# A change to a kernel

A Trainium2 kernel in raw Bass. Each change is traced through the code before it is run; then its result is given, and at the end why.

## The inputs

From the reference program:

~~~python
D_MODEL = 1024
BATCH = 1
SEQ = 256
DEPTH = 2
GRID_W = 64
CTX_LEN = 256
HEAD_DIM = 64
A_HEADS = (D_MODEL // HEAD_DIM) // 2
A_KV_HEADS = 2
A_WIDTH = A_HEADS * HEAD_DIM
B_HEADS = (D_MODEL // HEAD_DIM) // 2
B_WIDTH = B_HEADS * HEAD_DIM
DECAY_LORA = 64
ICLR_LORA = 64
GATE_LORA = 128
C_HEADS = D_MODEL // HEAD_DIM
C_KV_HEADS = 4
C_WIDTH = C_HEADS * HEAD_DIM
WINDOW = 128
Q_BLOCK = 128
D_FF = 2816
N_MOD = 9
ROPE_THETA = 10000.0
EPS = 1e-6
GN_EPS = 64e-5
NEG_BIG = -1e30
A_COLS = A_WIDTH + 2 * A_KV_HEADS * HEAD_DIM
A_SPLITS = (A_WIDTH, A_WIDTH + A_KV_HEADS * HEAD_DIM)
RWKV_COLS = 3 * B_WIDTH + 2 * DECAY_LORA + 2 * ICLR_LORA + GATE_LORA
RWKV_SPLITS = (B_WIDTH, 2 * B_WIDTH, 3 * B_WIDTH, 3 * B_WIDTH + 2 * DECAY_LORA,
               3 * B_WIDTH + 2 * DECAY_LORA + 2 * ICLR_LORA)
EVEN_COLS = A_COLS + RWKV_COLS
ODD_COLS = C_WIDTH + 2 * C_KV_HEADS * HEAD_DIM
ODD_SPLITS = (C_WIDTH, C_WIDTH + C_KV_HEADS * HEAD_DIM)
ATTN_QBLOCK = 128
def setup_inputs(seed=0):
    out = dict(first_inputs(seed))
    for name, value in second_inputs(seed + 1).items():
        if name != "x":
            out[name + "_2"] = value
    return out
def setup_inputs(seed=0):
    import zlib
    import numpy as np
    out = dict(_drawn_inputs(seed))
    spreads = {}
    factors = {'q_gain': 8.0,
     'k_gain': 8.0,
     'rwkv_w2': 4.206,
     'rwkv_k_k': 6.811,
     'rwkv_k_a': 4.948,
     'rwkv_gn_w': 8.0,
     'rwkv_gn_b': 8.0,
     'sink': 8.0,
     'l0_norm_2': 5.519,
     'l0_b_mod_2': 3.897,
     'l0_mla_q_norm_2': 8.0,
     'l0_mla_w_uq_2': 4.408,
     'l0_mla_kv_norm_2': 8.0,
     'l0_mlstm_conv_b_2': 64.0,
     'l0_mlstm_b_i_2': 63.922,
     'l0_mlstm_norm_2': 6.803,
     'l1_norm_2': 3.949,
     'l1_b_mod_2': 4.035,
     'l1_gla_norm_2': 8.0,
     'l1_na_rpb_2': 8.0}
    for name, (base, spread) in spreads.items():
        noise = np.random.default_rng([zlib.crc32(name.encode()), seed]).standard_normal(out[name].shape)
        drawn = base * np.exp(spread * noise) if base else spread * noise
        out[name] = __import__('jax').numpy.asarray(drawn.astype(out[name].dtype))
    for name, factor in factors.items():
        out[name] = (out[name] * factor).astype(out[name].dtype)
    return out
~~~

## The kernel

This version passes the check below. Parts that the changes do not touch are left out, as marked.

~~~python
from contextlib import ExitStack
import numpy as np
import concourse.bass as bass
from concourse import mybir
F32 = mybir.dt.float32
F32R = mybir.dt.float32r
I32 = mybir.dt.int32
ALU = mybir.AluOpType
ACT = mybir.ActivationFunctionType
AX = mybir.AxisListType
P = 128
D = 1024
KT = D // P
TC = 256
T = 2 * TC
TT = T // P
DFF = 2816
FT = DFF // P
GRID_W = 64
HD = 64
EPS, GN_EPS = 1e-6, 64e-5
NEG = -1e30
DECAY_C = float(np.exp(-0.5))
RING = 4
OUT_PARTS = (8, 7, 7)
# ... lines 26 to 29 left out
CTX, LAT, ALL = (0, TC), (TC, T), (0, T)
# ... lines 31 to 38 left out
TABLES = [("reset", T), ("ident64", HD), ("wmask", 2 * P), ("cosme", TC), ("sinme", TC), ("cosmo", TC), ("sinmo", TC), ("cosmk", TC),
          ("sinmk", TC)]
SMALL = [("w2", 512), ("a2", 512), ("g2", 512), ("wg", 256)]
def offsets(table):
    at, out = 0, {}
    for name, n in table:
        out[name] = (at, n)
        at += n
    return out, at
MOD_BATCHES = [(0, 16), (16, 60), (60, 80), (80, 124), (124, 144), (144, 188), (188, 192)]
LN_EXP = "natural_log_exp_and_others"
# ... lines 50 to 61 left out
SLABS = [("mods", MOD_BATCHES[0][1]), ffn_stage(0), ("even_in", 21), ("even_out", KT), ffn_stage(1), ffn_stage(2),
         ("odd_in", 12), ("odd_out", KT), ffn_stage(3), ("l0_in", 30), ("mla_up", 6), ("l0_out", KT), ("l1_in", 29),
         ("l1_out", KT)]
SLAB_AT, N_SLABS = offsets(SLABS)
MULTIPLIED = []
for stage, n in SLABS:
    MULTIPLIED += [(f"ffn_in{stage[-1]}", IN_SLABS), (f"ffn_out{stage[-1]}", OUT_SLABS)] if stage.startswith("ffn") else [(stage, n)]
DONE_AT, _ = offsets(MULTIPLIED)
# ... lines 70 to 76 stand in the diff
GAIN_NORMS = [("fgain", 0, 6), ("fn", 4, 9)]
FFN_BATCHES = (1, 3, 5)
FFNS = [(ALL, 2 * KT), (ALL, 8 * KT), (ALL, 72 + 2 * KT), (LAT, 72 + 8 * KT)]
LINEARS = [("even_in", 21, 1), ("odd_in", 12, 4), ("l0_in", 30, 6), ("l1_in", 29, 7)]
LINEAR_RUNS = [[(13, ALL), (3, ALL), (3, ALL), (2, ALL)], [(8, LAT), (4, ALL)], [(30, ALL)], [(1, ALL), (4, ALL), (4, ALL), (4, LAT), (8, ALL), (8, LAT)]]
# ... lines 82 to 92 left out
def linear_copies_before(p, who):
    return 2 + sum((n + 1 - who) // 2 for _, n, _ in LINEARS[:p])
# ... lines 95 to 103 left out
    return sum(len(attention_pairs(which)) for which in ATTENTIONS[:a])
def build(nc, xin, ctx2, condrows, stream_k, stream_f, vecs, consts, tables, small, nabias, out):
    VO, NV = offsets(VECS)
    CO, NCST = offsets(CONSTS)
    TO, _ = offsets(TABLES)
    SO, NS = offsets(SMALL)
    with ExitStack() as ctx:
        def sb(name, shape):
            return ctx.enter_context(nc.sbuf_tensor(name, shape, F32))
        def sem(name):
            return ctx.enter_context(nc.semaphore(name))
        X = sb("residual_stream", [P, KT, T])
        with ExitStack() as shared:
            H_HI = shared.enter_context(nc.sbuf_tensor("input_hi", [P, KT, T], F32R))
            HID = shared.enter_context(nc.sbuf_tensor("hidden_hi_lo", [P, 44, T], F32R))
            shared.enter_context(nc.sbuf_tensor("hidden_work", [P, 6, T], F32))
            H_LO = shared.enter_context(nc.sbuf_tensor("input_lo", [P, KT, T], F32R))
            SPLIT = shared.enter_context(nc.sbuf_tensor("weights_hi_lo", [P, 2, 2, D], F32R))
# ... lines 122 to 125 left out
        ring = sb("weight_ring", [P, RING, D])
# ... lines 127 to 129 left out
        MODS = sb("modulation", [P, 192, 2])
# ... lines 131 to 136 left out
        banks = ctx.enter_context(nc.psum_tensor("bank", [P, 8, 512], F32))
        pb = [banks[:, i, :] for i in range(8)]
# ... lines 139 to 148 left out
        def TAB(name, i=0, n=None):
            first = {"cosme": "cosme", "sinme": "cosme", "cosmo": "cosme", "sinmo": "cosme", "cosmk": "cosme",
# ... lines 151 to 164 left out
        def segments(cols):
            return [(s, a, b) for s, (a, b) in enumerate((CTX, LAT)) if a >= cols[0] and b <= cols[1]]
# ... lines 167 to 173 left out
        slot_full = [sem(f"slot_full{i}") for i in range(RING)]
        slab_done = sem("slab_multiplied")
# ... lines 176 to 180 left out
        hi_ready = sem("weights_hi_ready")
        split_ready = sem("weights_lo_ready")
        first_ready = sem("first_weights_lo_ready")
        tables_loaded = sem("tables_loaded")
        squared = sem("tile_squared")
        squares_added = sem("squares_of_tiles_added")
        summed = sem("squares_summed")
# ... lines 188 to 194 stand in the diff
        hidden_hi = sem("hidden_tile_hi_ready")
        hidden_split = sem("hidden_tile_lo_ready")
        ffn_added = sem("ffn_tile_added")
        mixer_added = sem("mixer_tile_added")
# ... lines 199 to 209 left out
        mixer_ready = sem("mixer_output_ready")
        def take(pe, n, i=None, per=0):
# ... lines 212 to 241 stand in the diff
            act.wait_ge(vectors_loaded, 16)
            act.wait_ge(prepared, 1)
# ... lines 244 to 247 left out
            act.activation(EXTRA[:, :, :], EXTRA[:, :, :], ACT.Silu).then_inc(cond_ready, 1)
        def inputs_scalar(act):
# ... lines 250 to 256 stand in the diff
            dve.memset(epsb[:, 0:1], EPS)
            dve.memset(epsb[:, 1:2], HD * EPS)
# ... lines 259 to 267 left out
        def counted(i, c, step):
            return c if i is None else i * step + c
# ... lines 270 to 274 left out
        def mod_place(dve, lo, i=None):
            o = VO["bmod0"][0] + lo
            at = slice(lo, lo + 4) if i is None else bass.ds(i * 4 + lo, 4)
            bias = vec[:, o:o + 4] if i is None else vec[:, bass.ds(i * 4 + o, 4)]
# ... lines 279 to 282 left out
        def first_mods_tensor(pe):
            pe.wait_ge(columns_ready, 1)
            for n in range(FIRST_MODS):
# ... lines 286 to 295 left out
                mm.then_inc(slab_done, 1)
# ... lines 297 to 303 left out
        def first_mods_scalar(act):
            for u in range(FIRST_MODS // UNIT):
                act.wait_ge(slab_done, UNIT * (u + 1))
                if u:
                    act.wait_ge(mod_turned, u)
                act.activation(MOD_ROWS, pb[MOD_BANK][:, 0:TC], ACT.Copy).then_inc(mod_copied, 1)
# ... lines 310 to 314 left out
        def mods_vector(dve, b):
            lo, hi = MOD_BATCHES[b]
            dve.drain()
            for q in range(lo // KT, hi // KT):
                group = MODS[:, q * KT:(q + 1) * KT, :]
                if q in MOD_SCALES:
                    dve.tensor_scalar(group, group, 1.0, None, ALU.add)
                    if MOD_SCALES[q] is not None:
                        dve.drain()
                        dve.tensor_tensor(group, group, along(V(MOD_SCALES[q], 0, KT), 2), ALU.mult)
                if q in MOD_HALF_GATES:
# ... lines 326 to 337 stand in the diff
            act.activation(WORK[:, 0, a:b], pb[bank][:, a:b], ACT.Ln, bias=epsb[:, 0:1], scale=1.0 / D)
            act.drain()
            act.activation(pb[bank + 1][:, a:b], WORK[:, 0, a:b], ACT.Exp, scale=-0.5).then_inc(rooted, 1)
        NORMED = WORK[:, 12:20, :]
# ... lines 342 to 360 stand in the diff
            for kt in range(1, KT - 1):
                pool.wait_ge(squared, place * KT + kt + 1)
                pool.tensor_tensor(SQ[:, 0, a:b], SQ[:, 0, a:b], SQ[:, kt, a:b], ALU.add)
                pool.drain()
            pool.drain().then_inc(squares_added, 1)
        def sum_squares(pe, cols, bank, place):
            a, b = cols
            added = place in ADDED_PLACES
            if added:
                pe.wait_ge(squares_added, ADDED_PLACES.index(place) + 1)
                pe.matmul(pb[bank][:, a:b], V("ones", 0, P), SQ[:, 0, a:b], start=True, stop=False)
            for kt in range(KT - 1 if added else 0, KT):
                pe.wait_ge(squared, place * KT + kt + 1)
                mm = pe.matmul(pb[bank][:, a:b], V("ones", 0, P), SQ[:, kt, a:b], start=kt == 0, stop=kt == KT - 1)
# ... lines 375 to 411 stand in the diff
                                         in1=pb[bank + 1][:, a:b], op0=ALU.mult, op1=ALU.mult).then_inc(scaled, 1)
        def linear_tensor(pe, p, between=None):
# ... lines 414 to 450 stand in the diff
                run += steps
            if beside is not None:
                for _ in beside:
                    pass
        def linear_out(at, i, a, b):
            return BIG[:, at, a:b] if i is None else BIG[:, bass.ds(i * 4 + at, 1), a:b].rearrange("p o t -> p (o t)")
        def linear_scalar(act, p, beside=None):
            stage, n, _ = LINEARS[p]
            n0, p0 = SLAB_AT[stage][0], DONE_AT[stage][0]
# ... lines 460 to 466 stand in the diff
                                   scale=linear_scale(p, m)).then_inc(copied[0], 1)
            linear_steps(act, p, step, beside)
        def linear_vector(dve, p, beside=None):
            stage, n, _ = LINEARS[p]
# ... lines 471 to 477 stand in the diff
                    out = linear_out(linear_place(p, m), i, a, b)
                    if linear_scale(p, m) == 1.0:
                        dve.tensor_copy(out, pb[m % 4][:, a:b]).then_inc(copied[1], 1)
                    else:
                        dve.tensor_scalar(out, pb[m % 4][:, a:b], linear_scale(p, m), None, ALU.mult).then_inc(copied[1], 1)
            linear_steps(dve, p, step, beside)
        def all_copied(eng, p, who):
            eng.wait_ge(copied[who], linear_copies_before(p + 1, who))
        def add_tile(dve, cols, x, gate, bank, added):
            for s, p, q in segments(cols):
# ... lines 488 to 490 left out
        OUT_HI, OUT_LO = HID[:, 0:KT, :], HID[:, KT:2 * KT, :]
# ... lines 492 to 501 stand in the diff
                            pe.wait_ge(mixer_split, r * KT + n + 1)
                        mm = split_product(pe, pb[k][:, a:b], k, kt, OUT_HI[:, kt, a:b], OUT_LO[:, kt, a:b], n == 0,
                                           n == KT - 1)
                    mm.then_inc(slab_done, 1)
# ... lines 506 to 518 stand in the diff
            n0, p0, s0 = SLAB_AT[stage][0], DONE_AT[stage][0], SPLIT_AT[stage][0]
            for n, kt in enumerate(MIXER_ORDER[r]):
                dve.wait_ge(mixer_hi, r * KT + n + 1)
                dve.tensor_tensor(OUT_LO[:, kt, a:b], H[:, kt, a:b], OUT_HI[:, kt, a:b].bitcast(F32), ALU.subtract)\
                   .then_inc(mixer_split, 1)
            for m in range(KT):
                if m + 2 < KT:
                    split_lo(dve, m, n0 + m + 2, s0 + m + 3)
                dve.wait_ge(slab_done, p0 + m + 1)
                add_tile(dve, cols, X[:, m, :], MODS[:, gate + m, :], pb[m % 4], mixer_added)
        HIDDEN, GATE = WORK[:, 17:19, :], WORK[:, 19, :]
# ... lines 530 to 553 stand in the diff
                    pe.wait_ge(ffn_added, i * 4 + (f * KT + k + 1))
# ... lines 555 to 561 stand in the diff
                            mm = split_product(pe, pb[4 + k][:, a:b], s, q, HID[:, t, a:b], HID[:, FT + t, a:b], t == 0,
                                               t == FT - 1)
                            t += 1
                        mm.then_inc(slab_done, 1)
        def out_slabs(f):
            n0 = SLAB_AT[f"ffn{f}"][0]
            return [(n0 + ffn_slab(f, IN_SLABS + s), OUT_PARTS[s % len(OUT_PARTS)] * P) for s in range(OUT_SLABS)]
        def hidden_tile(t, i, a, b):
            return HID[:, t, a:b] if i is None else HID[:, bass.ds(i * 2 + t, 1), a:b].rearrange("p o t -> p (o t)")
        def ffn_scalar(act, f):
# ... lines 572 to 584 stand in the diff
                        act.activation(hidden_tile(t + j, i, a, b), HIDDEN[:, j, a:b], ACT.Copy).then_inc(hidden_hi, 1)
                    else:
                        act.wait_ge(hidden, counted(i, 1 + f * FT + t + j + 1, 2))
                        act.activation(GATE[:, a:b], pb[2 * j][:, a:b], ACT.Silu).then_inc(gated, 1)
# ... lines 589 to 604 stand in the diff
                        dve.drain()
# ... lines 606 to 614 stand in the diff
                        dve.tensor_tensor(hidden_tile(FT + t + j, i, a, b), HIDDEN[:, j, a:b],
                                          hidden_tile(t + j, i, a, b).bitcast(F32), ALU.subtract).then_inc(hidden_split, 1)
                    if mods_beside(f):
                        mod_product(dve, n + 2 * k + 3, k, i, 8)
                if mods_beside(f):
                    mod_place(dve, MOD_BATCHES[FFN_BATCHES[f]][0] + 2 * t, i)
# ... lines 621 to 623 left out
            lo, hi = MOD_BATCHES[FFN_BATCHES[f] + 1] if mods_beside(f) else (0, 0)
            if mods_beside(f):
                mods_vector(dve, FFN_BATCHES[f])
            for s in range(2, len(slabs) + 2):
# ... lines 628 to 636 left out
                if (s - 1) % len(OUT_PARTS) == 0:
                    kt = (s - 1) // len(OUT_PARTS) - 1
                    dve.wait_ge(slab_done, p1 + s - 1)
# ... lines 640 to 643 left out
                    ins.then_inc(ffn_added, 1)
# ... lines 645 to 665 left out
        def attend_tensor(pe, a):
# ... lines 667 to 673 left out
            for it in range(n + 3):
                if it < n:
# ... lines 676 to 679 left out
                    for b in range(2):
                        q, k, _ = attention_operands(which, t, b, qt)
# ... lines 682 to 705 left out
        def attend_vector(dve, a):
# ... lines 707 to 713 left out
            for it in range(n + 4):
                if it < n:
# ... lines 716 to 723 left out
                    if which == "na":
                        bias = WORK[:, 0:8, :].rearrange("p a (b k) -> p (a b) k", k=TC)[:, 2 * it:2 * it + 2, :]
# ... lines 726 to 764 left out
        def attend_scalar(act, a):
# ... lines 766 to 768 left out
            for it in range(n + 2):
                if it < n:
# ... lines 771 to 776 left out
                    if which == "odd":
                        first = 0 if qt == 3 else 1
                        act.activation(st[:, 2 + first:4, :], st[:, first:2, :], ACT.Exp)
                    for b in range(2):
                        ins = act.activation(PROBS[it % 2][:, b, 0:nk], pb[2 * (it % 2) + b][:, 0:nk], ACT.Exp,
                                             bias=st[:, 0, b:b + 1], accum_out=st[:, 4, b:b + 1])
# ... lines 783 to 881 left out
        def mla_heads_scalar(act):
# ... lines 883 to 885 left out
            for i in range(5):
                act.activation(WORK[:, i, :], BIG[:, i, :], ACT.Square).then_inc(qk_squared, 1)
# ... lines 888 to 895 left out
            for h in range(8):
                act.wait_ge(slab_done, UPD + h // 2 + 1)
                act.activation(WORK[:, h, :], pb[h][:, :], ACT.Copy, scale=96 ** -0.5).then_inc(q_copied, 1)
            act.wait_ge(slab_done, UPD + 5)
            for t in range(4):
                act.activation(WORK[0:HD, 8 + t, :], pb[t][0:HD, :], ACT.Copy)
                act.activation(EXTRA[HD:P, t, :], pb[t][HD:P, :], ACT.Copy).then_inc(k_copied, 1)
# ... lines 903 to 907 left out
            for t in range(4):
                act.activation(WORK[HD:P, 8 + t, :], BIG[HD:P, 29, :], ACT.Copy).then_inc(rope_spread, 1)
        def mla_heads_tensor(pe):
# ... lines 911 to 914 left out
            for i in range(5):
                bank, first, last = (0, 0, 2) if i < 3 else (1, 3, 4)
# ... lines 917 to 922 left out
            for n in range(4):
# ... lines 924 to 933 left out
                mm.then_inc(slab_done, 1)
            for n in range(2):
# ... lines 936 to 941 left out
                mm.then_inc(slab_done, 1)
# ... lines 943 to 948 left out
        def mla_heads_vector(dve):
# ... lines 950 to 954 left out
            dve.wait_ge(slab_done, UPD + 6)
# ... lines 956 to 962 left out
            dve.drain().then_inc(mq_rotated, 1)
# ... lines 964 to 970 stand in the diff
            all_copied(pe, 3, 1)
# ... lines 972 to 1004 left out
        FACTORS = [[WORK[:, 12 + i, :] for i in range(3)], [SPARE[:, i, :] for i in range(3)]]
# ... lines 1006 to 1015 left out
        kk_squared, kk_summed, kk_rooted, kk_ready = (sem(f"removal_key_{x}") for x in ("squared", "summed", "rms", "ready"))
# ... lines 1017 to 1023 left out
        x_ready, x_copied = sem("off_block_product_ready"), sem("off_block_product_copied")
# ... lines 1025 to 1033 left out
        def wkv_ahead_vector(dve):
            for i in range(15):
                dve.drain()
                if i % 2 == 0:
                    dve.wait_ge(copied[0], linear_copies_before(0, 0) + i // 2 + 1)
# ... lines 1039 to 1166 left out
            def turn(n, i, bank):
                for tt in range(TT):
                    mm = pe.transpose(pb[bank][:, tok(tt)], FACTORS[n % 2][i][:, tok(tt)], C("ident"))
                mm.then_inc(factors_turned, 1)
# ... lines 1171 to 1528 left out
        ACOL, EMCOL = (WORK[:, 10, i * TT * ROWS:(i + 1) * TT * ROWS].rearrange("p (t r) -> p t r", r=ROWS) for i in range(2))
# ... lines 1530 to 1762 left out
        out_squared, out_summed, out_rooted = (sem(f"readout_{x}") for x in ("squared", "summed", "rms_ready"))
# ... lines 1764 to 1909 left out
        def gla_tensor(pe):
# ... lines 1911 to 1941 left out
            def mix(g):
                early, late = (2, 3) if g < 2 else (3, 2)
# ... lines 1944 to 2021 left out
        def _(pe):
# ... lines 2023 to 2060 left out
            gain_norm_tensor(pe, 1)
        @block.vector
# ... lines 2063 to 2098 stand in the diff
            gla_vector(dve)
            readout_vector(dve, 1)
# ... lines 2101 to 2103 left out
        def _(act):
# ... lines 2105 to 2143 left out
        def load_table(pool, first, last, stage):
            a, b = TO[first][0], sum(TO[last])
            pool.wait_ge(slab_done, sum(DONE_AT[stage]))
            pool.dma_start(SPARE[:, :, :].rearrange("p a t -> p (a t)")[:, 3 * T:3 * T + b - a], tables[:, a:b])\
                .then_inc(tables_loaded, 16)
        @block.gpsimd
        def _(pool):
# ... lines 2151 to 2161 stand in the diff
            wkv_gpsimd(pool)
            first_splits_gpsimd(pool, "even_out")
            pool.wait_ge(mixer_ready, KT)
# ... lines 2165 to 2190 stand in the diff
        @block.sync
        def _(sp):
            sp.dma_start(vec[:, :], vecs).then_inc(vectors_loaded, 16)
            sp.dma_start(X[:, :, :], xin).then_inc(x_loaded, 16)
            def last_read(n):
                stage = [name for name, (at, _) in SLAB_AT.items() if at <= n][-1]
                q = n - SLAB_AT[stage][0]
                if stage.startswith("ffn"):
                    f = int(stage[-1])
                    slabs = [ffn_slab(f, s) for s in range(IN_SLABS + OUT_SLABS)]
                    each = 2 if mods_beside(f) else 1
# ... lines 2202 to 2215 stand in the diff
                    left, count, step = last_read(n - RING)
                    sp.wait_ge(left, count if i is None else i * step + count)
                sp.dma_start(ring[:, n % RING, 0:src.shape[-1]], src).then_inc(slot_full[n % RING], 16)
            row = 0
            for stage, count in SLABS:
                n = SLAB_AT[stage][0]
                first, looped = min(count, RING if n == 0 else 2 * RING), count
# ... lines 2223 to 2227 left out
                turns = (looped - first) // RING
# ... lines 2229 to 2246 left out
            sp.dma_start(out, X[:, :, TC:T]).then_inc(stored, 16)
# ... lines 2248 to 2292 left out
def lay_out(a):
# ... lines 2294 to 2305 left out
    def ffn(f, w_in, w_out):
        w_in = tiled(w_in.reshape(D, 2, FT, P).transpose(0, 2, 1, 3).reshape(D, 2 * DFF))
        slabs = [w_in[:2]]
        if mods_beside(f):
            lo, hi = MOD_BATCHES[2 * f + 1][0], MOD_BATCHES[2 * f + 2][1]
# ... lines 2311 to 2340 left out
        cols = np.concatenate([q, none(32)] if h % 2 == 0 else [q[64:], none(32), q[:64]])
# ... lines 2342 to 2376 left out
    bias = a["l1_na_rpb_2"][:, k // GRID_W - q // GRID_W + 7, np.clip(k % GRID_W - q % GRID_W + 15, 0, 30)]
    start = np.clip(q % GRID_W - 8, 0, GRID_W - 16)
    inside = (k % GRID_W >= start) & (k % GRID_W < start + 16)
    bias = np.where(inside, bias, np.float32(NEG))
    bias = np.stack([bias[2 * t + b, (qt - 2) * P:(qt - 1) * P] for t, qt in attention_pairs("na") for b in range(2)], 1)
# ... lines 2382 to 2401 left out
~~~

## The check

Each version is built for the chip and then run in the instruction-level simulator with its race detector on. The run must end, and the outputs must be finite and agree with the reference within bounds. A version can fail by a data race, a semaphore race, a deadlock, NaN or inf, wrong values, a read of memory that it has not written, or a refusal by the build. The simulator fills memory that was never written with NaN and refuses most reads of bytes that still belong to an earlier tile. The race detector takes semaphore waits and drains, with what follows from them, as order. Queue order serves between TensorE's matmuls and transposes, except in the row-tile case below; on another engine it does not order a compute instruction's write after an earlier compute instruction's read, whatever the distance. It also counts as data races, when nothing orders them, two engines on one PSUM bank and 32-partition quadrant, reads included; two matmuls from different row tiles of one tiling mode into one bank and quadrant; and two Pool instructions in which different Q7 cores both read or both write the same 16 partitions, the cores being counted from each operand's start partition. A wait on an engine's compute instruction covers its earlier compute instructions. Most reads of SBUF or PSUM bytes last written under another tensor's name are refused, padding included.

## Change 1, to the kernel above

~~~diff
--- before.py
+++ after.py
@@ -70,7 +70,11 @@
 SPLIT_AT, _ = offsets([(stage, n) for stage, (_, n) in DONE_AT.items()
                        if not stage.startswith(("mods", "mla_up"))])
 FIRST_SPLITS = [stage for stage in SPLIT_AT if not stage.startswith("ffn_out")]
-VECTOR_SPLIT_AT, _ = offsets([(stage, n - 2 if stage in FIRST_SPLITS else n) for stage, (_, n) in SPLIT_AT.items()])
+def gpsimd_splits(stage):
+    return 0 if stage.startswith("ffn_out") else 2 if stage.endswith("_out") else 1
+FIRST_AT, _ = offsets([(stage, gpsimd_splits(stage)) for stage in FIRST_SPLITS])
+VECTOR_SPLIT_AT, _ = offsets([(stage, n - gpsimd_splits(stage)) for stage, (_, n) in SPLIT_AT.items()])
+EARLY = -1
 NORMS = [(ALL, 0, KT, 0, 0), (ALL, 3 * KT, 4 * KT, 0, 1), (ALL, 6 * KT, 7 * KT, 4, 2),
          (ALL, 72, 72 + KT, 0, 3), (ALL, 72 + 3 * KT, 72 + 4 * KT, 0, 4), (LAT, 72 + 6 * KT, 72 + 7 * KT, 4, 5),
          (ALL, 144, 144 + KT, 2, 7), (ALL, 168, 168 + KT, 4, 8)]
@@ -188,7 +192,7 @@
         rooted = sem("rms_ready")
         scaled = sem("tile_scaled")
         modulated = sem("tile_modulated")
-        input_split = sem("tile_split")
+        input_split = [sem("tile_split_by_vector"), sem("tile_split_by_gpsimd")]
         copied = [sem("tile_copied_by_scalar"), sem("tile_copied_by_vector")]
         gated = sem("gate_tile_silu")
         hidden = sem("hidden_tile_ready")
@@ -212,30 +216,47 @@
             full = 16 * (n // RING + 1)
             pe.wait_ge(slot_full[n % RING], full if i is None else i * (16 * per // RING) + full)
             return ring[:, n % RING, :]
+        EARLY_SPLIT = HID[:, 36:40, :].rearrange("p (h a) t -> p h (a t)", h=2)
+        def split_place(place):
+            return EARLY_SPLIT if place == EARLY else SPLIT[:, place % 2, :, :]
         def split_hi(act, place, n, words=D, i=None, per=0):
             w = take(act, n, i, per)
-            act.activation(SPLIT[:, place % 2, 0, 0:words], w[:, 0:words], ACT.Copy).then_inc(hi_ready, 1)
+            act.activation(split_place(place)[:, 0, 0:words], w[:, 0:words], ACT.Copy).then_inc(hi_ready, 1)
         def split_lo(eng, place, n, count, words=D, ready=split_ready):
             eng.wait_ge(hi_ready, count)
-            eng.tensor_tensor(SPLIT[:, place % 2, 1, 0:words], ring[:, n % RING, 0:words],
-                              SPLIT[:, place % 2, 0, 0:words].bitcast(F32), ALU.subtract).then_inc(ready, 1)
+            eng.tensor_tensor(split_place(place)[:, 1, 0:words], ring[:, n % RING, 0:words],
+                              split_place(place)[:, 0, 0:words].bitcast(F32), ALU.subtract).then_inc(ready, 1)
         def first_slab(stage, k):
             return SLAB_AT["ffn" + stage[-1] if stage.startswith("ffn") else stage][0] + k
-        def first_splits_scalar(act, stage):
+        def first_split_scalar(act, stage, k):
             names = list(SPLIT_AT)
             if stage != names[0]:
-                last = names[names.index(stage) - 1]
-                act.wait_ge(slab_done, sum(DONE_AT[last]))
-            for k in range(2):
-                split_hi(act, k, first_slab(stage, k))
+                at, n = DONE_AT[names[names.index(stage) - 1]]
+                act.wait_ge(slab_done, at + n - 1 if k == 0 and n % 2 == 0 else at + n)
+            split_hi(act, EARLY if k == 2 else k, first_slab(stage, k))
         def first_splits_gpsimd(pool, stage):
-            for k in range(2):
+            for k in range(gpsimd_splits(stage)):
                 split_lo(pool, k, first_slab(stage, k), SPLIT_AT[stage][0] + k + 1, D, first_ready)
+        def first_splits_vector(dve, stage):
+            for k in (1, 2):
+                split_lo(dve, EARLY if k == 2 else k, first_slab(stage, k), SPLIT_AT[stage][0] + k + 1)
+        def wait_input(pe, norm, kt):
+            pe.wait_ge(input_split[kt % 2], norm * KT // 2 + kt // 2 + 1)
+        def first_products(pe, stage, norm, cols):
+            a, b = cols
+            pe.wait_ge(first_ready, FIRST_AT[stage][0] + 1)
+            pe.wait_ge(split_ready, VECTOR_SPLIT_AT[stage][0] + 1)
+            for kt in range(KT):
+                wait_input(pe, norm, kt)
+                for m in range(2):
+                    mm = split_product(pe, pb[m][:, a:b], m, kt, H_HI[:, kt, a:b], H_LO[:, kt, a:b], kt == 0, kt == KT - 1)
+                    if kt == KT - 1:
+                        mm.then_inc(slab_done, 1)
         def split_product(pe, out, place, q, x_hi, x_lo, first, last):
-            w = slice(q * P, (q + 1) * P)
-            pe.matmul(out, SPLIT[:, place % 2, 0, w], x_hi, start=first, stop=False)
-            pe.matmul(out, SPLIT[:, place % 2, 0, w], x_lo, start=False, stop=False)
-            return pe.matmul(out, SPLIT[:, place % 2, 1, w], x_hi, start=False, stop=last)
+            w, weights = slice(q * P, (q + 1) * P), split_place(place)
+            pe.matmul(out, weights[:, 0, w], x_hi, start=first, stop=False)
+            pe.matmul(out, weights[:, 0, w], x_lo, start=False, stop=False)
+            return pe.matmul(out, weights[:, 1, w], x_hi, start=False, stop=last)
         def setup_scalar(act):
             act.sem_inc(copied[0], 2)
             act.sem_inc(gated, 2)
@@ -250,7 +271,6 @@
             act.wait_ge(x_loaded, 16)
         def setup_vector(dve):
             dve.sem_inc(copied[1], 2)
-            dve.sem_inc(split_ready, 2)
             dve.sem_inc(hidden, 2)
             dve.sem_inc(ffn_added, 4)
             dve.sem_inc(mixer_added, 4)
@@ -326,12 +346,25 @@
                     dve.tensor_scalar(group, group, 0.5, None, ALU.mult)
             dve.drain().then_inc(mods_ready, 1)
         SQ = WORK[:, 20:28, :]
-        def square_tiles(act, cols, x_ready, x0):
+        def square_tile(act, cols, kt, x_ready, x0):
             a, b = cols
-            for kt in range(KT):
-                if x_ready is not None:
-                    act.wait_ge(x_ready, x0 + kt)
-                act.activation(SQ[:, kt, a:b], X[:, kt, a:b], ACT.Square).then_inc(squared, 1)
+            if x_ready is not None:
+                act.wait_ge(x_ready, x0 + kt)
+            act.activation(SQ[:, kt, a:b], X[:, kt, a:b], ACT.Square).then_inc(squared, 1)
+        def last_squares(act, cols, x_ready, x0, stage):
+            early = KT - 1 if x_ready is ffn_added else 5
+            for kt in range(early, KT - 2):
+                square_tile(act, cols, kt, x_ready, x0)
+            if stage is not None:
+                first_split_scalar(act, stage, 0)
+            if early < KT - 1:
+                square_tile(act, cols, KT - 2, x_ready, x0)
+            act.preload_act_table_set(LN_EXP)
+            if stage is not None:
+                first_split_scalar(act, stage, 1)
+            square_tile(act, cols, KT - 1, x_ready, x0)
+            if stage is not None:
+                first_split_scalar(act, stage, 2)
         def root(act, cols, bank, place):
             a, b = cols
             act.wait_ge(summed, place + 1)
@@ -342,19 +375,31 @@
         def norm_scalar(act, n, stage, x_ready=None, x0=0):
             cols, shift, scale, bank, place = NORMS[n]
             a, b = cols
-            act.preload_act_table_set(LN_EXP)
-            square_tiles(act, cols, x_ready, x0)
+            if n in (0, 6):
+                act.preload_act_table_set(LN_EXP)
+                for kt in range(KT):
+                    square_tile(act, cols, kt, x_ready, x0)
+            else:
+                last_squares(act, cols, x_ready, x0, stage)
             root(act, cols, bank, place)
             if n == 0:
                 first_mods_scalar(act)
-            first_splits_scalar(act, stage)
+                for k in range(3):
+                    first_split_scalar(act, stage, k)
             act.wait_ge(mods_ready, (1, 2, 3, 4, 4, 5, 6, 6)[n])
             for kt in range(KT):
                 act.wait_ge(scaled, place * KT + kt + 1)
-                for s, p, q in segments(cols):
-                    ins = act.activation(H_HI[:, kt, p:q], NORMED[:, kt, p:q], ACT.Identity,
-                                         bias=MODS[:, shift + kt, s:s + 1])
-                ins.then_inc(modulated, 1)
+                if kt % 2:
+                    for s, p, q in segments(cols):
+                        act.activation(NORMED[:, kt, p:q], NORMED[:, kt, p:q], ACT.Identity,
+                                       bias=MODS[:, shift + kt, s:s + 1])
+                    act.drain()
+                    act.activation(H_HI[:, kt, a:b], NORMED[:, kt, a:b], ACT.Copy).then_inc(modulated, 1)
+                else:
+                    for s, p, q in segments(cols):
+                        ins = act.activation(H_HI[:, kt, p:q], NORMED[:, kt, p:q], ACT.Identity,
+                                             bias=MODS[:, shift + kt, s:s + 1])
+                    ins.then_inc(modulated, 1)
         ADDED_PLACES = [place for place in range(len(NORMS) + len(GAIN_NORMS)) if place not in (0, 7)]
         def add_squares_gpsimd(pool, cols, place):
             a, b = cols
@@ -375,37 +420,46 @@
             mm.then_inc(summed, 1)
         def norm_tensor(pe, n):
             sum_squares(pe, NORMS[n][0], NORMS[n][3], NORMS[n][4])
-        def norm_vector(dve, n):
+        def norm_vector(dve, n, stage):
             cols, shift, scale, bank, place = NORMS[n]
             a, b = cols
             if n == 0:
                 first_mods_vector(dve)
+            if n != 6:
+                first_splits_vector(dve, stage)
             dve.wait_ge(rooted, place + 1)
-            for kt in range(KT + 2):
+            for kt in range(KT + 1):
                 if kt < KT:
                     for s, p, q in segments(cols):
                         ins = dve.scalar_tensor_tensor(out=NORMED[:, kt, p:q], in0=X[:, kt, p:q],
                                                        scalar=MODS[:, scale + kt, s:s + 1], in1=pb[bank + 1][:, p:q],
                                                        op0=ALU.mult, op1=ALU.mult)
                     ins.then_inc(scaled, 1)
-                if kt >= 2:
-                    lo = kt - 2
+                if kt % 2:
+                    lo = kt - 1
                     dve.wait_ge(modulated, n * KT + lo + 1)
                     for s, p, q in segments(cols):
                         ins = dve.scalar_tensor_tensor(out=H_LO[:, lo, p:q], in0=NORMED[:, lo, p:q],
                                                        scalar=MODS[:, shift + lo, s:s + 1],
                                                        in1=H_HI[:, lo, p:q].bitcast(F32), op0=ALU.add, op1=ALU.subtract)
-                    ins.then_inc(input_split, 1)
+                    ins.then_inc(input_split[0], 1)
+        def norm_gpsimd(pool, n):
+            a, b = NORMS[n][0]
+            for kt in range(1, KT, 2):
+                pool.wait_ge(modulated, n * KT + kt + 1)
+                pool.tensor_tensor(H_LO[:, kt, a:b], NORMED[:, kt, a:b], H_HI[:, kt, a:b].bitcast(F32), ALU.subtract)\
+                    .then_inc(input_split[1], 1)
         def gain_norm_scalar(act, g, x_ready, x0):
             _, bank, place = GAIN_NORMS[g]
-            act.preload_act_table_set(LN_EXP)
-            square_tiles(act, LAT, x_ready, x0)
+            last_squares(act, LAT, x_ready, x0, None if g else "l0_in")
             root(act, LAT, bank, place)
         def gain_norm_tensor(pe, g):
             sum_squares(pe, LAT, *GAIN_NORMS[g][1:])
         def gain_norm_vector(dve, g):
             gain, bank, place = GAIN_NORMS[g]
             a, b = LAT
+            if g == 0:
+                first_splits_vector(dve, "l0_in")
             dve.wait_ge(rooted, place + 1)
             for kt in range(KT):
                 dve.scalar_tensor_tensor(out=X[:, kt, a:b], in0=X[:, kt, a:b], scalar=V(gain, kt),
@@ -414,37 +468,48 @@
             stage, n, norm = LINEARS[p]
             def product(m, i, cols):
                 a, b = cols
-                c = VECTOR_SPLIT_AT[stage][0] + m + 1
+                c = VECTOR_SPLIT_AT[stage][0] + m
                 pe.wait_ge(split_ready, c if i is None else i * 4 + c)
                 c = linear_copies_before(p, m % 2) - 2 + m // 2 + 1
                 pe.wait_ge(copied[m % 2], c if i is None else i * 2 + c)
                 for kt in range(KT):
-                    if m == 0:
-                        pe.wait_ge(input_split, norm * KT + kt + 1)
-                    mm = split_product(pe, pb[m % 4][:, a:b], m, kt, H_HI[:, kt, a:b], H_LO[:, kt, a:b], kt == 0,
-                                       kt == KT - 1)
+                    mm = split_product(pe, pb[m % 4][:, a:b], EARLY if m == 2 else m, kt, H_HI[:, kt, a:b], H_LO[:, kt, a:b],
+                                       kt == 0, kt == KT - 1)
                 mm.then_inc(slab_done, 1)
-            pe.wait_ge(first_ready, 2 * FIRST_SPLITS.index(stage) + 2)
+            for who in range(2):
+                pe.wait_ge(copied[who], linear_copies_before(p, who) - 1)
+            first_products(pe, stage, norm, LINEAR_RUNS[p][0][1])
             run = 0
             for r, (steps, cols) in enumerate(LINEAR_RUNS[p]):
-                if steps // 4:
-                    with pe.Fori(0, steps // 4) as i:
+                m = max(run, 2)
+                while m < run + steps and m < 4:
+                    product(m, None, cols)
+                    m += 1
+                turns = max(0, run + steps - m) // 4
+                if turns:
+                    with pe.Fori(0, turns) as i:
                         for k in range(4):
-                            product(run + k, i, cols)
-                for m in range(run + steps // 4 * 4, run + steps):
-                    product(m, None, cols)
+                            product(m + k, i, cols)
+                for k in range(m + 4 * turns, run + steps):
+                    product(k, None, cols)
                 run += steps
                 if between is not None:
                     between(r)
         def linear_steps(eng, p, step, beside=None):
             n, run = LINEARS[p][1], 0
             for steps, cols in LINEAR_RUNS[p]:
-                turns = 0 if beside is not None else max(0, min(steps, n - 2 - run) // 4)
+                at = run
+                while at < run + steps and at < 4:
+                    step(at, None, cols)
+                    if beside is not None and at:
+                        next(beside, None)
+                    at += 1
+                turns = 0 if beside is not None else max(0, min(run + steps, n - 2) - at) // 4
                 if turns:
                     with eng.Fori(0, turns) as i:
                         for k in range(4):
-                            step(run + k, i, cols)
-                for m in range(run + 4 * turns, run + steps):
+                            step(at + k, i, cols)
+                for m in range(at + 4 * turns, run + steps):
                     step(m, None, cols)
                     if beside is not None and m:
                         next(beside, None)
@@ -460,7 +525,7 @@
             def step(m, i, cols):
                 a, b = cols
                 act.wait_ge(slab_done, p0 + m + 1 if i is None else i * 4 + (p0 + m + 1))
-                if i is not None or m + 2 < n:
+                if i is not None or 0 < m < n - 2:
                     split_hi(act, m, n0 + m + 2, D, i, 4)
                 if m % 2 == 0:
                     act.activation(linear_out(linear_place(p, m), i, a, b), pb[m % 4][:, a:b], ACT.Copy,
@@ -471,7 +536,7 @@
             n0, p0, s0 = SLAB_AT[stage][0], DONE_AT[stage][0], SPLIT_AT[stage][0]
             def step(m, i, cols):
                 a, b = cols
-                if i is not None or m + 2 < n:
+                if i is not None or 0 < m < n - 2:
                     split_lo(dve, m, n0 + m + 2, s0 + m + 3 if i is None else i * 4 + (s0 + m + 3))
                 if m % 2:
                     dve.wait_ge(slab_done, p0 + m + 1 if i is None else i * 4 + (p0 + m + 1))
@@ -492,10 +557,10 @@
         def residual_tensor(pe, r):
             stage, (a, b), _ = RESIDUALS[r]
             s0 = VECTOR_SPLIT_AT[stage][0]
-            pe.wait_ge(first_ready, 2 * FIRST_SPLITS.index(stage) + 2)
+            pe.wait_ge(first_ready, FIRST_AT[stage][0] + 2)
             with pe.Fori(0, KT // 4) as i:
                 for k in range(4):
-                    pe.wait_ge(split_ready, i * 4 + (s0 + k + 1))
+                    pe.wait_ge(split_ready, i * 4 + (s0 + k - 1))
                     pe.wait_ge(mixer_added, i * 4 + (r * KT + k + 1))
                     for n, kt in enumerate(MIXER_ORDER[r]):
                         if k == 0:
@@ -506,13 +571,17 @@
         def residual_scalar(act, r):
             stage, (a, b), _ = RESIDUALS[r]
             n0, p0 = SLAB_AT[stage][0], DONE_AT[stage][0]
-            first_splits_scalar(act, stage)
+            x0 = 4 + r * KT + 1
+            for k in range(2):
+                first_split_scalar(act, stage, k)
             for n, kt in enumerate(MIXER_ORDER[r]):
                 act.wait_ge(mixer_ready, r * KT + n + 1)
                 act.activation(OUT_HI[:, kt, a:b], H[:, kt, a:b], ACT.Copy).then_inc(mixer_hi, 1)
             for m in range(2, KT):
                 act.wait_ge(slab_done, p0 + m - 1)
                 split_hi(act, m, n0 + m)
+                if m >= 3:
+                    square_tile(act, (a, b), m - 3, mixer_added, x0)
         def residual_vector(dve, r):
             stage, cols, gate = RESIDUALS[r]
             a, b = cols
@@ -530,24 +599,29 @@
         def ffn_loop(eng, f, turn):
             n0, p0, turns = SLAB_AT[f"ffn{f}"][0], DONE_AT[f"ffn_in{f}"][0], FT // 2 - 1
             each = 2 if mods_beside(f) else 1
-            with eng.Fori(0, turns) as i:
-                turn(i, n0, p0, 0, each)
-            turn(None, n0 + 4 * each * turns, p0 + 4 * turns, 2 * turns, each)
+            turn(None, n0, p0, 0, each, True, False)
+            with eng.Fori(0, turns - 1) as i:
+                turn(i, n0 + 4 * each, p0 + 4, 2, each, False, False)
+            turn(None, n0 + 4 * each * turns, p0 + 4 * turns, 2 * turns, each, False, True)
         def ffn_tensor(pe, f):
             a, b = FFNS[f][0]
             stage = f"ffn_in{f}"
             norm, s0 = (0, 2, 3, 5)[f], VECTOR_SPLIT_AT[stage][0]
-            pe.wait_ge(first_ready, 2 * FIRST_SPLITS.index(stage) + 2)
-            with pe.Fori(0, FT // 2) as i:
+            pe.wait_ge(gated, f * FT + 1)
+            pe.wait_ge(hidden, f * FT + 1)
+            first_products(pe, stage, norm, (a, b))
+            def product(m, k, i, t):
+                pe.wait_ge(split_ready, counted(i, s0 + m, 4))
+                pe.wait_ge(hidden if k % 2 else gated, counted(i, f * FT + t + k // 2 + 1, 2))
+                for kt in range(KT):
+                    mm = split_product(pe, pb[k][:, a:b], EARLY if m == 2 else k, kt, H_HI[:, kt, a:b], H_LO[:, kt, a:b],
+                                       kt == 0, kt == KT - 1)
+                mm.then_inc(slab_done, 1)
+            product(2, 2, None, 0)
+            product(3, 3, None, 0)
+            with pe.Fori(0, FT // 2 - 1) as i:
                 for k in range(4):
-                    pe.wait_ge(split_ready, i * 4 + (s0 + k + 1))
-                    pe.wait_ge(hidden if k % 2 else gated, i * 2 + (f * FT + k // 2 + 1))
-                    for kt in range(KT):
-                        if k == 0:
-                            pe.wait_ge(input_split, norm * KT + kt + 1)
-                        mm = split_product(pe, pb[k][:, a:b], k, kt, H_HI[:, kt, a:b], H_LO[:, kt, a:b], kt == 0,
-                                           kt == KT - 1)
-                    mm.then_inc(slab_done, 1)
+                    product(4 + k, k, i, 2)
             s0 = VECTOR_SPLIT_AT[f"ffn_out{f}"][0]
             with pe.Fori(0, KT // 4) as i:
                 for k in range(4):
@@ -555,7 +629,7 @@
                     t = 0
                     for part, n in enumerate(OUT_PARTS):
                         s = len(OUT_PARTS) * k + part
-                        pe.wait_ge(split_ready, i * 4 * len(OUT_PARTS) + (s0 + s + 3))
+                        pe.wait_ge(split_ready, i * 4 * len(OUT_PARTS) + (s0 + s + 1))
                         for q in range(n):
                             if k == 0:
                                 pe.wait_ge(hidden_split, f * FT + t + 1)
@@ -572,13 +646,13 @@
             a, b = FFNS[f][0]
             slabs = out_slabs(f)
             p1 = DONE_AT[f"ffn_out{f}"][0]
-            def turn(i, n, p, t, each):
+            def turn(i, n, p, t, each, first, last):
                 for k in range(4):
                     j = k // 2
                     act.wait_ge(slab_done, counted(i, p + k + 1, 4))
-                    if i is None and k >= 2:
+                    if last and k >= 2:
                         split_hi(act, k, *slabs[k - 2])
-                    else:
+                    elif not first or k:
                         split_hi(act, k, n + each * k + 2, D, i, 4 * each)
                     if k % 2:
                         act.wait_ge(hidden, counted(i, 2 + f * FT + t + j + 1, 2))
@@ -589,16 +663,19 @@
             act.preload_act_table(ACT.Silu)
             if mods_beside(f):
                 condition_scalar(act, f)
-            act.wait_ge(input_split, ((0, 2, 3, 5)[f] + 1) * KT)
+            for who in range(2):
+                act.wait_ge(input_split[who], ((0, 2, 3, 5)[f] + 1) * KT // 2)
             ffn_loop(act, f, turn)
             for s in range(2, len(slabs)):
                 act.wait_ge(slab_done, p1 + s - 1)
                 split_hi(act, s, *slabs[s])
+                if s >= 5 and s % 3 == 2:
+                    square_tile(act, (a, b), s // 3 - 1, ffn_added, 4 + f * KT + 1)
         def ffn_vector(dve, f):
             (a, b), gate = FFNS[f]
             slabs, s0, s1 = out_slabs(f), SPLIT_AT[f"ffn_in{f}"][0], SPLIT_AT[f"ffn_out{f}"][0]
             n0, p1 = SLAB_AT[f"ffn{f}"][0], DONE_AT[f"ffn_out{f}"][0]
-            def turn(i, n, p, t, each):
+            def turn(i, n, p, t, each, first, last):
                 for k in range(4):
                     j = k // 2
                     if k % 2:
@@ -606,9 +683,9 @@
                         dve.wait_ge(slab_done, counted(i, p + k + 1, 4))
                         dve.wait_ge(gated, counted(i, 2 + f * FT + t + j + 1, 2))
                         dve.tensor_tensor(HIDDEN[:, j, a:b], GATE[:, a:b], pb[k][:, a:b], ALU.mult).then_inc(hidden, 1)
-                    if i is None and k >= 2:
+                    if last and k >= 2:
                         split_lo(dve, k, slabs[k - 2][0], s1 + k - 1, slabs[k - 2][1])
-                    else:
+                    elif not first or k:
                         split_lo(dve, k, n + each * k + 2, counted(i, s0 + 2 * t + k + 3, 4))
                     if k % 2:
                         dve.wait_ge(hidden_hi, counted(i, f * FT + t + j + 1, 2))
@@ -964,7 +1041,7 @@
             rotate(dve, [(BIG[:, 29, :], pb[0], TAB("cosmk"), TAB("sinmk"))], 1.0, WORK[:, 20:21, :], mk_turned)
             dve.drain().then_inc(heads_ready, 1)
         def na_heads_gpsimd(pool):
-            pool.wait_ge(modulated, 8 * KT)
+            pool.wait_ge(slab_done, DONE_AT["l1_in"][0] + 4)
             pool.dma_start(WORK[:, 0:8, :].rearrange("p a b -> p (a b)"), nabias).then_inc(nab_loaded, 16)
         def na_heads_tensor(pe):
             all_copied(pe, 3, 0)
@@ -2063,36 +2140,36 @@
         def _(dve):
             setup_vector(dve)
             dve.wait_ge(x_loaded, 16)
-            norm_vector(dve, 0)
+            norm_vector(dve, 0, "ffn_in0")
             ffn_vector(dve, 0)
             dve.wait_ge(consts_loaded, 16 * 2)
-            norm_vector(dve, 1)
+            norm_vector(dve, 1, "even_in")
             linear_vector(dve, 0, wkv_ahead_vector(dve))
             even_heads_vector(dve)
             attend_vector(dve, 0)
             wkv_vector(dve)
             wkv_readout_vector(dve)
             residual_vector(dve, 0)
-            norm_vector(dve, 2)
+            norm_vector(dve, 2, "ffn_in1")
             ffn_vector(dve, 1)
-            norm_vector(dve, 3)
+            norm_vector(dve, 3, "ffn_in2")
             ffn_vector(dve, 2)
-            norm_vector(dve, 4)
+            norm_vector(dve, 4, "odd_in")
             linear_vector(dve, 1)
             odd_heads_vector(dve)
             attend_vector(dve, 1)
             residual_vector(dve, 1)
-            norm_vector(dve, 5)
+            norm_vector(dve, 5, "ffn_in3")
             ffn_vector(dve, 3)
             gain_norm_vector(dve, 0)
-            norm_vector(dve, 6)
+            norm_vector(dve, 6, "l0_in")
             linear_vector(dve, 2)
             mla_heads_vector(dve)
             attend_vector(dve, 2)
             mlstm_vector(dve)
             readout_vector(dve, 0)
             residual_vector(dve, 2)
-            norm_vector(dve, 7)
+            norm_vector(dve, 7, "l1_in")
             linear_vector(dve, 3, gla_ahead_vector(dve))
             na_heads_vector(dve)
             attend_vector(dve, 3)
@@ -2151,11 +2228,13 @@
             pool.wait_ge(slab_done, 12)
             pool.dma_start(EXTRA[:, :, :], condrows[:, 0, :]).then_inc(cond_loaded, 16)
             first_splits_gpsimd(pool, "ffn_in0")
+            norm_gpsimd(pool, 0)
             pool.wait_ge(slab_done, FIRST_MODS + 2)
             pool.dma_start(cst[:, :], consts).then_inc(consts_loaded, 16)
             pool.dma_start(smallw[:, :], small).then_inc(consts_loaded, 16)
             add_squares_gpsimd(pool, NORMS[1][0], NORMS[1][4])
             first_splits_gpsimd(pool, "even_in")
+            norm_gpsimd(pool, 1)
             pool.wait_ge(consts_loaded, 16 * 2)
             wkv_keys(pool, 0)
             load_table(pool, "reset", "ident64", "even_in")
@@ -2165,26 +2244,32 @@
             pool.dma_start(EXTRA[:, :, :], condrows[:, 0, :]).then_inc(cond_loaded, 16)
             add_squares_gpsimd(pool, NORMS[2][0], NORMS[2][4])
             first_splits_gpsimd(pool, "ffn_in1")
+            norm_gpsimd(pool, 2)
             add_squares_gpsimd(pool, NORMS[3][0], NORMS[3][4])
             first_splits_gpsimd(pool, "ffn_in2")
+            norm_gpsimd(pool, 3)
             pool.wait_ge(mod_read, MOD_BATCHES[4][1] - FIRST_MODS)
             pool.dma_start(EXTRA[:, :, :], condrows[:, 1, :]).then_inc(cond_loaded, 16)
             add_squares_gpsimd(pool, NORMS[4][0], NORMS[4][4])
             first_splits_gpsimd(pool, "odd_in")
+            norm_gpsimd(pool, 4)
             load_table(pool, "wmask", "wmask", "odd_in")
             first_splits_gpsimd(pool, "odd_out")
             pool.wait_ge(scaled, 5 * KT)
             pool.dma_start(X[:, :, 0:TC], ctx2).then_inc(ctx2_loaded, 16)
             add_squares_gpsimd(pool, NORMS[5][0], NORMS[5][4])
             first_splits_gpsimd(pool, "ffn_in3")
+            norm_gpsimd(pool, 5)
             add_squares_gpsimd(pool, LAT, GAIN_NORMS[0][2])
             first_splits_gpsimd(pool, "l0_in")
+            norm_gpsimd(pool, 6)
             convolution_gpsimd(pool)
             load_table(pool, "cosme", "sinmk", "l0_in")
             spread_positions_gpsimd(pool)
             first_splits_gpsimd(pool, "l0_out")
             add_squares_gpsimd(pool, NORMS[7][0], NORMS[7][4])
             first_splits_gpsimd(pool, "l1_in")
+            norm_gpsimd(pool, 7)
             na_heads_gpsimd(pool)
             first_splits_gpsimd(pool, "l1_out")
             add_squares_gpsimd(pool, LAT, GAIN_NORMS[1][2])
@@ -2202,14 +2287,14 @@
                     if q not in slabs:
                         return mod_read, MOD_BATCHES[2 * f + 1][0] - FIRST_MODS + (q - 3) // 2 + 1, RING // each
                     s = slabs.index(q)
-                    if s < 2:
-                        return first_ready, 2 * FIRST_SPLITS.index(f"ffn_in{f}") + s + 1, 0
-                    s += VECTOR_SPLIT_AT[f"ffn_in{f}"][0] + 1
-                    return split_ready, s, RING // each
+                    if s == 0:
+                        return first_ready, FIRST_AT[f"ffn_in{f}"][0] + 1, 0
+                    return split_ready, VECTOR_SPLIT_AT[f"ffn_in{f}"][0] + s, RING // each
                 if stage in SPLIT_AT:
-                    if q < 2:
-                        return first_ready, 2 * FIRST_SPLITS.index(stage) + q + 1, 0
-                    return split_ready, VECTOR_SPLIT_AT[stage][0] + q + 1, RING
+                    by_gpsimd = gpsimd_splits(stage)
+                    if q < by_gpsimd:
+                        return first_ready, FIRST_AT[stage][0] + q + 1, 0
+                    return split_ready, VECTOR_SPLIT_AT[stage][0] + q - by_gpsimd + 1, RING
                 return slab_done, DONE_AT[stage][0] + q + 1, RING
             def load(n, src, i=None):
                 if n >= RING:
~~~

### Trace

1. The diff, hunk by hunk.
 - Constants: `gpsimd_splits` gives 0, 1 or 2 first slabs to GpSimd; `FIRST_AT`, `VECTOR_SPLIT_AT` and `EARLY = -1` follow.
 - `input_split` becomes two semaphores, by vector and by gpsimd.
 - `EARLY_SPLIT` is `HID[:, 36:40, :]`, a third place for weights. `split_hi`, `split_lo` and `split_product` go through `split_place`. New: `first_split_scalar`, `first_splits_vector`, `wait_input`, and `first_products`, which multiplies slabs 0 and 1 side by side into `pb[0]` and `pb[1]`.
 - Setup: `dve.sem_inc(split_ready, 2)` is removed.
 - Squares: `square_tile` and `last_squares`; splits are placed between squares.
 - Norm: odd tiles get their bias in place in `NORMED`, and GpSimd forms their `H_LO`; even tiles stay on VectorE.
 - Linear: `first_products`, then products from m = 2; loops start at m = 4.
 - Residual: first-split counts change, and some squares move in.
 - FFN: the first turn is peeled on ScalarE and VectorE; TensorE calls `first_products`, then products 2 and 3, then the loop.
 - `na_heads_gpsimd` waits on `slab_done`. The engine programs add the new calls. `last_read` is recounted.

2. Counts of `hi_ready`. A linear stage of n slabs gives 3 first splits, then one at each m with `0 < m < n - 2`, which is n - 3. The total is n, as `SPLIT_AT` needs. In `odd_in`, m = 0..3 are single steps, one turn covers 4..7, and 8..11 are single. In `l0_in` there are (28 - 4) // 4 = 6 turns covering 4..27, then 28 and 29. No loop passes n - 2. The FFN skips the split at k = 0 of its first turn, since slab 2 was split early; its counts close as well.

3. Counts of `split_ready`. Without the setup increment of 2, stage `ffn_in0` starts at `VECTOR_SPLIT_AT` 0. VectorE does slab 1 (count 1) and slab 2 (count 2). `first_products` waits for +1, which is slab 1; `product(2, ...)` waits for `s0 + 2`, which is slab 2. For a residual, two slabs belong to GpSimd, and `s0 + k - 1` gives 1 at k = 2 and at most 0 past the base for k = 0, 1. In the FFN's output part the old `s0 + s + 3` becomes `s0 + s + 1`, the removed 2. These agree.

4. Does `EARLY_SPLIT` overwrite something live? `HID[36:40]` holds low parts of hidden tiles 14..17, read until the previous `ffn_out` ends. For k = 2 the wait is `at + n`, the whole previous stage. In the FFN, VectorE writes tile 36 at t = 14, well after `slab_done` covers product 2. For k = 0 with n even, place 0 was last used by slab n - 2, which `at + n - 1` covers. For the first stage nothing precedes. What `BIG` shares with `HID` is in left-out lines, so that overlap for the linear stages is not settled here.

5. The odd tiles. ScalarE adds the bias into `NORMED[kt]` after `scaled`, drains, copies into `H_HI`, and increments `modulated`. GpSimd waits `n * KT + kt + 1` and subtracts SBUF operands only, which is legal for that engine. VectorE's even tile waits `modulated` at `n * KT + lo + 1`. `input_split[0]` and `[1]` each gain 4 per norm, and `wait_input` asks `norm * 4 + kt // 2 + 1`. This closes.

6. The banks of `first_products`. `NORMS[0]` is `(ALL, 0, KT, 0, 0)`, unpacked as `cols, shift, scale, bank, place`, so bank is 0. `root` ends with `act.activation(pb[bank + 1][:, a:b], ... ACT.Exp, scale=-0.5)`, so the reciprocal roots stand in `pb[1]`, columns 0:512. `norm_vector` reads them for every tile: `in1=pb[bank + 1][:, p:q]`, kt = 0..7. Does TensorE write `pb[1]` while those reads are still to come?
 - VectorE, kt = 0: reads `pb[1]`, `scaled` to 1.
 - VectorE, kt = 1: reads `pb[1]`, `scaled` to 2; then, with lo = 0, waits `modulated` >= 1, writes `H_LO[0]`, and increments `input_split[0]` to 1.
 - VectorE, kt = 2..7: six more tiles read `pb[1]`, in two segments each.
 - TensorE, `first_products(pe, "ffn_in0", 0, ALL)`: `wait_input(pe, 0, 0)` asks `input_split[0]` >= 1. Then for m = 0 it writes `pb[0]`, and for m = 1 it runs `split_product(pe, pb[1][:, 0:512], 1, 0, ..., True, False)`, which has start set and overwrites all of bank 1.
 The last VectorE read known to be finished at that moment is kt = 1's.

7. Could another wait hold TensorE back until tile 7 is scaled? Ahead of the loop stand `gated` >= 1 and `hidden` >= 1, both met by setup increments of 2; `first_ready` >= 1, from GpSimd's split of slab 0; and `split_ready` >= 1, from `first_splits_vector`, which VectorE issues before it waits on `rooted`. None of them depends on a later tile. `wait_input(pe, 0, 1)` comes only after both products of kt = 0. The calls between `norm_tensor` and `ffn_tensor` are left out but unchanged by the diff, and the wait inside the kt loop shows that input 0 is meant to suffice.

8. Why the old order was sound here: its m = 0 product used `pb[0]`, whose only reader, ScalarE's Ln, is behind `rooted`, and it waited for all eight `input_split` tiles before product 1 touched `pb[1]`. The interleaving moves the `pb[1]` write ahead of VectorE's reads 2..7. The Trainium skill's PSUM page says that hardware does not arbitrate between two engines in one bank and quadrant: it raises a collision, and colliding reads return wrong data. Here no semaphore or drain orders the matmul with the read, so the detector has an unordered write and read of the same bytes. Later the matmul's values would also stand in for the reciprocal roots.

9. Other stages. `even_in` uses `NORMS[1]`, bank 0, with LINEAR columns ALL, so it repeats the conflict on `pb[1]`; `ffn_in2` with `NORMS[3]` does so too. `ffn_in1` uses bank 4, so its roots in `pb[5]` are clear of `pb[0]` and `pb[1]`.

10. Could an earlier stop hide it? Up to the first FFN, GpSimd runs `first_splits_gpsimd` then `norm_gpsimd(pool, 0)`, and ScalarE runs root, `first_mods_scalar`, the three splits, then the tiles. VectorE's `first_splits_vector` waits only on those splits. No cycle shows. The slab order in `last_read`, with modulation slabs at q = 3, 5, ..., leaves q = 0, 1, 2 as weights, matching `first_slab`. The new view of `HID` is 2 by 1024 words and legal.

11. Weighing. The `pb[1]` conflict in `ffn_in0` comes first, at kt = 0, and no wait prevents it on any schedule; wrong values would be its consequence. The sharing of `BIG` with `HID` is only unseen. The forecast is a data race on PSUM bank 1 between TensorE's second first product and VectorE's scaling of tiles 2 to 7.

Verdict before the run: it fails with a data race (chance of passing: 4 in 100).

### Result

The version failed with a data race.

~~~text
PsumBankConflict: PSUM bank conflict (core 0): PE WRITE(bank) and the earlier DVE READ(bank) both use PSUM bank 1, partitions 0-31, and nothing orders them: the earlier instruction is DVE instruction #22 and engine PE is only synchronized with DVE instructions through #18.
Prior Instruction I-10805 : DVE TensorScalarPtr out=[dt.float32@work_set+7936:[[14336, 128], [1, 256]]] in=[dt.float32@residual_stream_set+1792:[[4096, 128], [1, 256]], dt.float32@modulation_set+23:[[384, 128], [1, 1]], dt.float32@bank_set+768:[[4096, 128], [1, 256]]] op0=AluOpType.mult reverse0=False op1=AluOpType.mult reverse1=False apply_transpose=False is_tensor_scalar_addr=False is_scalar_tensor_tensor=True is_tensor_tensor_scan=False negate_second_output=False  update:S[tile_scaled]++1
Current Instruction I-181 :  PE Matmult out=[dt.float32@bank_set+512:[[4096, 128], [1, 512]]] in=[dt.float32r@input_hi_set:[[4096, 128], [1, 512]], dt.float32r@weights_hi_lo_set+2048:[[4096, 128], [1, 128]]] start_tensor_calc=True stop_tensor_calc=False tile_size=(128, 128) tile_position=(0, 0) 
~~~

## Trying a fix

Steps 6 and 9 found this fault. TensorE's start matmul at bank_set+512 is `pb[1]`; the DVE read at bank_set+768, with residual_stream_set+1792, is tile 3's latent half. `NORMS[1]`, `NORMS[3]` and `NORMS[4]` can move to banks 2 and 3; `NORMS[0]`, near left-out bank uses, gets a wait on `scaled`.

~~~diff
--- before.py
+++ after.py
@@ -76,6 +76,6 @@
 VECTOR_SPLIT_AT, _ = offsets([(stage, n - gpsimd_splits(stage)) for stage, (_, n) in SPLIT_AT.items()])
 EARLY = -1
-NORMS = [(ALL, 0, KT, 0, 0), (ALL, 3 * KT, 4 * KT, 0, 1), (ALL, 6 * KT, 7 * KT, 4, 2),
-         (ALL, 72, 72 + KT, 0, 3), (ALL, 72 + 3 * KT, 72 + 4 * KT, 0, 4), (LAT, 72 + 6 * KT, 72 + 7 * KT, 4, 5),
+NORMS = [(ALL, 0, KT, 0, 0), (ALL, 3 * KT, 4 * KT, 2, 1), (ALL, 6 * KT, 7 * KT, 4, 2),
+         (ALL, 72, 72 + KT, 2, 3), (ALL, 72 + 3 * KT, 72 + 4 * KT, 2, 4), (LAT, 72 + 6 * KT, 72 + 7 * KT, 4, 5),
          (ALL, 144, 144 + KT, 2, 7), (ALL, 168, 168 + KT, 4, 8)]
 GAIN_NORMS = [("fgain", 0, 6), ("fn", 4, 9)]
@@ -250,4 +250,6 @@
                 wait_input(pe, norm, kt)
                 for m in range(2):
+                    if kt == 0 and m == 1 and NORMS[norm][3] == 0:
+                        pe.wait_ge(scaled, (NORMS[norm][4] + 1) * KT)
                     mm = split_product(pe, pb[m][:, a:b], m, kt, H_HI[:, kt, a:b], H_LO[:, kt, a:b], kt == 0, kt == KT - 1)
                     if kt == KT - 1:
~~~

In `ffn_in0` the write of `pb[1]` follows all eight scalings, which need no product, so no cycle arises. Elsewhere the roots stand in `pb[3]`, and products 2 and 3 follow all input tiles. Banks 2 and 3 are free after an FFN, since `hidden_split` covers their reads. The remaining risk is a hidden second fault, most likely `EARLY_SPLIT` against `WORK` or work in left-out lines. Chance of passing: 66 in 100.

The patched version failed with a data race.

~~~text
RaceCondition: Single-core race (core 0)
WRITE(work) without proper synchronization with prior op READ(work) which is Pool instruction #9, but this WRITE is only synchronized with Pool instructions through #4.
Prior Instruction I-17233 :  PL TensorTensor wait:S[tile_modulated]>=4 out=[dt.float32r@input_lo_set+1536:[[4096, 128], [1, 512]]] in=[dt.float32@work_set+7680:[[14336, 128], [1, 512]], dt.float32@input_hi_set+1536:[[4096, 128], [1, 512]]] op=AluOpType.subtract  update:S[tile_split_by_gpsimd]++1
[cut]
~~~

### A second try, on top of the first

The bank conflict of the first try is gone, and another fault that it hid shows. Pool instruction #9 reads work_set+7680, tile 15, which is `NORMED[:, 3]`, and increments `tile_split_by_gpsimd`. The WRITE(work) and its engine are cut off. It is likely VectorE's first `mod_product`, whose body is left out. At k = 0 of `ffn_vector`'s first turn, `elif not first or k:` skips `split_lo`. Its wait on `hi_ready` had followed ScalarE's wait on `input_split`. The odd tiles' readers also moved to GpSimd. So nothing holds VectorE until GpSimd has read. A repair must order `ffn_vector`'s writes behind GpSimd's reads; waiting on both `input_split` semaphores does that. The printed linear steps already have it, through `slab_done`.

~~~diff
--- before.py
+++ after.py
@@ -678,4 +678,6 @@
             slabs, s0, s1 = out_slabs(f), SPLIT_AT[f"ffn_in{f}"][0], SPLIT_AT[f"ffn_out{f}"][0]
             n0, p1 = SLAB_AT[f"ffn{f}"][0], DONE_AT[f"ffn_out{f}"][0]
+            for who in range(2):
+                dve.wait_ge(input_split[who], ((0, 2, 3, 5)[f] + 1) * KT // 2)
             def turn(i, n, p, t, each, first, last):
                 for k in range(4):
~~~

Each norm adds 4 to both semaphores, so norms 0, 2, 3 and 5 ask 4, 12, 16 and 24, as in `ffn_scalar`. GpSimd's subtractions need only `modulated`, and VectorE has already issued its part, so no cycle arises. The wait covers all reads of `NORMED`, from either engine. What stays open is a further fault behind this one, in left-out code beside the linear stages or around `EARLY_SPLIT`. Chance of passing: 70 in 100.

The patched version passed the check.

The runs confirm both repairs together; the patched version was not run on a chip. They cure the faults. The moved banks keep the interleaving. In `ffn_in0`, TensorE gives up the early start of product 1, which now waits until all eight tiles are scaled; both products of the later tiles stand behind it in the queue. The first try's "Elsewhere the roots stand in `pb[3]`" holds for `even_in`, `ffn_in2`, `odd_in` and `l0_in`; `ffn_in1`, `ffn_in3` and `l1_in` have bank 4 and their roots in `pb[5]`, which the first products do not touch either. That VectorE's first `mod_product` was the racing write was guessed from left-out lines, and the passing run fits it. Neither the moved banks nor the wait was tested alone.

## Why change 1 failed

The rule for the first fault is in the stated check and in the Trainium skill's PSUM page: two engines may not use one bank and quadrant unordered. Before the change, only product 0 waited tile by tile, into `pb[0]`, and product 1 came after all eight inputs, so it followed every scaling read of the roots in `pb[1]`.

The second fault falls under the rule that an engine's write must be ordered after an earlier read of the same bytes, by a semaphore or, where the read is the same engine's, by a drain. Queue order does not supply it, even on VectorE itself. In the old first turn, `split_lo` at k = 0 supplied it through `hi_ready`, which came after ScalarE's wait for the whole input. The change drops that split from the first turn and hands the odd tiles' `H_LO` to GpSimd. The wait on both `input_split` semaphores restores the order.

A chip can be harmed by the first fault: per that page colliding reads mostly return wrong data, and a read that comes after the matmul's write finds the roots overwritten. By the second, a chip may subtract from overwritten values if VectorE's write comes first.

The trace in hindsight. Step 6 decided the first fault, and step 8 named what protected the old order.

The trace missed the second fault. Step 2 noted that the FFN skips the split at k = 0 of its first turn and checked only the counts. Step 5 closed the counts of GpSimd's odd tiles. Neither asked what else the skipped wait had ordered, now that GpSimd reads `NORMED`.

Step 1 says of the linear products "loops start at m = 4". That holds for the first run of `even_in`, `odd_in` and `l0_in`. The second run of `odd_in` starts its TensorE loop at 8, and the loops of `l1_in` start at 5, 9, 13 and 21. It does not touch the finding.

Step 9 leaves out `odd_in`, whose `NORMS[4]` also had bank 0. The patched version moves `even_in`, `ffn_in2` and `odd_in` to bank 2; their conflicts were never reached in a run.

Step 4 left `BIG` against `HID` open because of left-out lines, and step 7 passed over left-out calls. The patched version shows that the simulator accepts the early place.

To carry over. When a loop interchange makes a second matmul start after the first input tile instead of the last, check which engine still reads that matmul's PSUM bank for the later tiles. When a change skips an instruction, check what its wait had ordered for the writes behind it.
